# Token block: windowed attention, gated recurrence, residual projection and seven-product feed-forward

A Trainium2 kernel in Tile, and a series of changes to it. Each change is traced through the code, then its result is given.

In the token projections and the feed-forward the kernel splits each fp32 operand into an F32R high part and a remainder and forms a product from three matmuls. `phase1` walks four chunks of token tiles with twenty weight columns each, and calls lists of steps for the recurrence, the normalization and the modulation. `phase2` runs windowed attention in pairs of heads, `phase3a` projects and adds the residual, and `phase4` and `phase5` compute the feed-forward with a seven-product block scheme. SBUF and PSUM tiles come from pools whose tags rotate over `bufs` slots, and DRAM scratch tiles such as `self.h2s` carry data between phases. `self.store` queues a write that the next `self.step()` issues, and the framework derives the semaphore waits between accesses to a tile from the order in which the code accesses it.

## The inputs

The reference program's inputs, by name, type and shape:

~~~text
x_prompt: float32 [1, 128, 1024]
x_sample: float32 [1, 2048, 1024]
cache_k: float32 [1, 1, 128, 8, 64]
cache_v: float32 [1, 1, 128, 8, 64]
state_lru: float32 [1, 1, 2, 512]
c: float32 [1, 1024]
c_ctx: float32 [1024]
w_mod: float32 [1, 1024, 6144]
b_mod: float32 [1, 6144]
norm1: float32 [1, 1024]
norm2: float32 [1, 1024]
w_in: float32 [1, 1024, 2560]
w_out: float32 [1, 1024, 1024]
rpb: float32 [1, 8, 15, 31]
conv_w: float32 [1, 4, 512]
conv_b: float32 [1, 512]
lru_a: float32 [1, 2, 512]
lru_wr: float32 [1, 2, 8, 64, 64]
lru_br: float32 [1, 2, 512]
lru_wi: float32 [1, 2, 8, 64, 64]
lru_bi: float32 [1, 2, 512]
w_gate: float32 [1, 1024, 2816]
w_up: float32 [1, 1024, 2816]
w_down: float32 [1, 2816, 1024]
norm_final: float32 [1024]
~~~

## The kernel

This version passes the check below. Parts that the changes do not touch are left out, as marked.

~~~python
from contextlib import ExitStack
import concourse.bass as bass
import concourse.tile as tile
from concourse import mybir
F32 = mybir.dt.float32
F32R = mybir.dt.float32r
BF16 = mybir.dt.bfloat16
AF = mybir.ActivationFunctionType
OP = mybir.AluOpType
PSUM = bass.MemoryType.PSUM
DRAM = bass.MemoryType.DRAM
D = 1024
NTOK = 2176
NT = 17
KT = 8
NFF = 22
EPS = 1e-6
NEG = -1e30
P_C, P_N1, P_N2, P_CW, P_CB, P_LA, P_BR, P_BI, P_ST, NP = 0, 16, 24, 32, 48, 52, 60, 68, 76, 84
ROWS = [(0, 12, 4, 0), (4, 16, 0, 1), (12, 16, 0, 1), (20, 12, 0, 2)]
COLS = [(0, 24, 8, 0), (8, 32, 0, 1), (24, 32, 0, 1), (40, 24, 0, 2)]
UPCHUNKS = [list(range(6, 12)), list(range(12, 17)), list(range(0, 6))]
PAIRS = [(6, 7), (8, 9), (10, 11), (12, 13), (14, 15), (16, 1), (2, 3), (4, 5)]
KC = [(0, 4), (4, 8), (8, 11)]
PASSES = [(0, 5), (2, 3, 6), (1, 4)]
T_ROWS = [12, 16, 12]
T_COLS = [24, 32, 24]
# ... lines 28 to 34 left out
MOFF, MW = mask_offsets()
def f32(ap):
    return ap.bitcast(F32)
def spans(tiles, i, j):
    out = []
    for n, t in enumerate(tiles):
# ... lines 41 to 48 left out
class Body:
    def __init__(self, tc, A):
        self.tc, self.nc, self.A = tc, tc.nc, A
        self.late = []
    def pool(self, name, side=None, space=None):
        kw = dict(name=name, bufs=1, reuse_waits="tile")
        if side is not None:
            kw["side"] = side
        if space is not None:
            kw["space"] = space
            if space == DRAM:
                kw.pop("reuse_waits")
        return self.tc.alloc_tile_pool(**kw)
    def store(self, dst, src):
        self.late.append((dst, src))
    def step(self):
        for dst, src in self.late:
            self.nc.sync.dma_start(dst, src)
        self.late = []
    def b1(self):
        return self.ps.tile([128, 512], F32, name="b1", bufs=4)
    def b2(self):
        return self.ps.tile([128, 1024], F32, name="b2", bufs=2)
    def mm(self):
        return self.ps.tile([128, 512], F32, name="mm", bufs=4)
    def ax(self):
        return self.ps.tile([128, 512], F32, name="ax", bufs=4)
    def bank(self):
        return self.ps.tile([128, 512], F32, name="pp", bufs=8)
    def split(self, hi, lo, src, he, le):
        if he == "act":
            self.nc.scalar.activation(hi, src, AF.Copy)
        elif he == "dve":
            self.nc.vector.tensor_copy(hi, src)
        else:
            self.nc.gpsimd.tensor_scalar(hi, src, 1.0, 0.0, op0=OP.mult, op1=OP.add)
        e = self.nc.vector if le == "dve" else self.nc.gpsimd
        e.tensor_sub(lo, src, f32(hi))
    def weight(self, pool, src, tag, rawtag, bufs, he, le, rawbufs=2, width=1024):
        raw = pool.tile([128, width], F32, name=rawtag, bufs=rawbufs)
        self.nc.sync.dma_start(raw, src)
        hi = pool.tile([128, width], F32R, name=tag + "h", bufs=bufs)
        lo = pool.tile([128, width], F32R, name=tag + "l", bufs=bufs)
        self.split(hi, lo, raw, he, le)
        return hi, lo
    def rstd(self, pool, x, junk):
        nc = self.nc
        ss = pool.tile([128, 4], F32, name="ss", bufs=3)
# ... lines 97 to 100 left out
    def setup(self):
# ... lines 102 to 105 left out
        self.qs = dp.tile([4, 2, 128, NTOK], F32R, name="qs_s")
        self.ks = dp.tile([4, 2, 128, 2304], F32R, name="ks_s")
        self.vr = dp.tile([2048, 512], F32, name="vr_s")
        self.vs = dp.tile([4, 8, 128, 512], F32, name="vs_s")
        self.vctx = dp.tile([128, 512], F32, name="vctx_s")
        self.lrs = dp.tile([4, 128, 4, NTOK], F32, name="lrs_s")
        self.mix = dp.tile([8, 128, NTOK], F32, name="mix_s")
        self.x2s = dp.tile([NT, 128, D], F32, name="x2_s")
        self.acts = dp.tile([NT, 128, NFF, 128], F32, name="act_s")
        self.tw = [dp.tile([11, 128, n], F32, name=f"tw{i}_s") for i, n in enumerate((1024, 512))]
        self.asum = dp.tile([8, 2, 128, 11, 128], F32, name="as_s")
        self.us = dp.tile([9, 3, 128, 512], F32, name="u_s")
        self.gs = dp.tile([4, 1024], F32, name="g_s")
        self.h2s = dp.tile([8, 128, NTOK], F32, name="h2_s")
        self.tzs = dp.tile([8, 128, 512], F32, name="tz_s")
        self.prm = cp.tile([128, NP], F32, name="prm")
        nc.sync.dma_start(self.prm, A["prm"])
        self.ident = cp.tile([128, 128], F32, name="ident")
        nc.sync.dma_start(self.ident, A["ident"])
        self.mhalf = cp.tile([128, 1], F32, name="mhalf")
        nc.vector.memset(self.mhalf, -0.5)
        self.A1 = cp.tile([128, 8, 2], F32, name="A1")
        self.B1 = cp.tile([128, 8, 2], F32, name="B1")
        self.A2 = cp.tile([128, 8, 2], F32, name="A2")
        self.B2 = cp.tile([128, 8, 2], F32, name="B2")
        self.st = cp.tile([128, 8], F32, name="st")
        self.bstate = cp.tile([128, 4], F32, name="bstate")
        self.c8 = cp.tile([128, 8], F32, name="c8")
        self.nc8 = cp.tile([128, 8], F32, name="nc8")
        self.c16 = cp.tile([128, 8], F32, name="c16")
        self.carry = cp.tile([128, 4], F32, name="carry")
        self.sc = cp.tile([128, 8, 32], F32, name="sc")
# ... lines 138 to 142 left out
    def adaln_load(self, b, k, wp):
        t = []
        for h in range(2):
            wm = wp.tile([128, 1024], F32, name="wm", bufs=4)
# ... lines 147 to 149 left out
        return t
    def adaln_part(self, ps, wm, k, first, last):
        for g in range(4):
            self.nc.tensor.matmul(ps[32 * g:32 * g + 32, :], self.sc[:, k, :],
                                  wm[g] if len(wm) == 4 else wm[g // 2][:, 512 * (g % 2):512 * (g % 2) + 512],
                                  start=first, stop=last)
    def adaln_steps(self, b, wp, ep, M):
        bm = ep.tile([128, 640], F32, name="eg", bufs=3)[:, :512]
        self.nc.sync.dma_start(bm, self.A["bm"][b])
        for q in range(4):
            w = [self.adaln_load(b, 2 * q + i, wp) for i in range(2)]
            yield
            ps = self.ax()
            for i in range(2):
                self.adaln_part(ps, w[i], 2 * q + i, i == 0, i == 1)
            yield
            self.nc.vector.tensor_add(M, ps, bm if q == 0 else M)
            if q < 3:
                yield
        yield
        t = self.columns(M)
        yield
        for r in range(2):
            self.keep_row(2 * b - 2 + r, M, 2 * b - 2, r)
        if b == 1:
            self.shift_cols(self.B2, t, 2)
        else:
            self.scale_cols(self.A2, t, 0, P_N2)
# ... lines 178 to 182 left out
    def shift_cols(self, dst, t, g0):
        for g in range(2):
            self.nc.vector.tensor_copy(dst[:, 4 * g:4 * g + 4, :], t[:, :, g0 + g, 0:2])
# ... lines 186 to 195 left out
    def grow(self, dst, i):
        s = self.gs[i:i + 1, :]
        self.nc.sync.dma_start(dst, bass.AP(tensor=s.tensor, offset=s.offset, ap=[[0, 128], [1, D]]))
    def decay(self, wp):
        nc = self.nc
        a = self.prm[:, P_LA:P_LA + 8]
        e = wp.tile([128, 8], F32, name="dk_e")
        z = wp.tile([128, 8], F32, name="dk_z")
        z2 = wp.tile([128, 8], F32, name="dk_z2")
        s = wp.tile([128, 8], F32, name="dk_s")
# ... lines 206 to 224 left out
    def normed(self, xp, x, bufs):
        xh = xp.tile([128, D], F32, name="xh", bufs=bufs)
# ... lines 227 to 244 left out
    def phase1(self):
# ... lines 246 to 251 left out
        self.Mg = hp.tile([128, 512], F32, name="Mg")
# ... lines 253 to 255 left out
        R, W = {}, {}
        def raw_weights(i):
            if i < len(seq):
                R[i] = wp.tile([128, 1024], F32, name="wr", bufs=3)
                nc.sync.dma_start(R[i], A["win"][seq[i]])
        def weights(i, he="dve"):
            if i < len(seq):
                hi = wp.tile([128, 1024], F32R, name="wh", bufs=3)
                lo = wp.tile([128, 1024], F32R, name="wl", bufs=3)
                self.split(hi, lo, R.pop(i), he, "gp")
                W[i] = hi, lo
        def load_x(t):
            x = xp.tile([128, D], F32, name="x", bufs=2)
# ... lines 269 to 272 left out
        hf = xp.tile([128, KT, 640], F32, name="hf")
        M0 = ep.tile([128, 640], F32, name="eg", bufs=3)[:, :512]
        bm = ep.tile([128, 640], F32, name="eg", bufs=3)[:, :512]
        ps = self.ax()
        xt, wm, xh = {}, {}, {}
        def prep0(t):
            rs = self.rstd(xp, xt[t], xp.tile([128, D], F32, name="xh", bufs=1))
            nc.vector.tensor_scalar(xt[t], xt[t], rs, None, op0=OP.mult)
# ... lines 281 to 283 left out
        def load_x0(t):
            if t < 2:
                xt[t] = load_x(t)
            else:
                xt[t] = wp.tile([128, 1024], F32, name="wr", bufs=3)
                nc.sync.dma_start(xt[t], A["x"][128 * t:128 * t + 128, :])
        def load_w(k):
# ... lines 291 to 294 left out
            for g in range(4):
                i = 4 * k - 8 + g
                w = f32(hp.tile([128, 640], F32R, name=("hh%d" if i < 8 else "hl%d") % (i % 8)))[:, :512]
# ... lines 298 to 329 left out
        self.gwh = lp.tile([128, 16, 128], F32R, name="gwh")
        self.gwl = lp.tile([128, 16, 128], F32R, name="gwl")
        graw = []
        for i in range(2):
            graw.append(xp.tile([128, 1024], F32, name="wm", bufs=4))
# ... lines 335 to 338 left out
        def cached_keys():
            ck = ep.tile([128, 640], F32, name="eg", bufs=3)[:, :512]
            nc.sync.dma_start(ck, A["ckT"])
            ckh = ep.tile([128, 640], F32R, name="eh", bufs=2)[:, :512]
            ckl = ep.tile([128, 640], F32R, name="el", bufs=2)[:, :512]
# ... lines 344 to 346 left out
        def split_chunk(c):
            n = 640 if c == 0 else 512
            hi, lo = [], []
            for k in range(KT):
                h = hp.tile([128, 640], F32R, name=f"hh{k}")
                l = hp.tile([128, 640], F32R, name=f"hl{k}")
                if c == 0:
                    for r, a, b in ((1, 0, 128), (0, 128, 640)):
                        x, sc, sh = hf[:, k, a:b], self.A1[:, k, r:r + 1], self.B1[:, k, r:r + 1]
                        if k % 2:
                            nc.scalar.activation(x, x, AF.Identity, scale=sc, bias=sh)
                        else:
                            nc.vector.tensor_scalar(x, x, sc, sh, op0=OP.mult, op1=OP.add)
                self.split(h[:, :n], l[:, :n], hfs[c][:, k, :n], "dve" if c == 0 and k % 2 == 0 else "act",
                           "gp" if c == 0 and k % 2 else "dve")
                hi.append(h)
                lo.append(l)
            return hi, lo
# ... lines 365 to 367 left out
        for c in range(4):
            nt = len(chunks[c])
            n = 128 * nt
            pcs = [(0, 384), (384, 640)] if c == 0 else [(0, 512)]
            pre = {i: [] for i in range(21)}
            side = {i: [] for i in range(21)}
            late = {i: [] for i in range(21)}
            lru = {i: [] for i in range(21)}
            for m in range(4):
                t = 1 + (3 if c == 3 else 4) * m
                u = self.lru(c, m)
                nx = lambda u=u: next(u, None)
                for dt, order in ((0, 1), (1, 1), (2, 3), (3, 3), (4, 4), (5, 0), (5, 2)):
                    lru[t + dt].append((order, m, nx))
                late[t + 1].append(nx)
                late[t + 2].append(nx)
            for i in lru:
                side[i] += [f for _, _, f in sorted(lru[i], key=lambda z: z[:2])]
            if c < 3:
                xl, xs = [], []
                for j, t in enumerate(chunks[c + 1]):
                    i = 4 + 4 * j
                    side[max(0, i - 4)].append(lambda t=t, xl=xl: xl.append(load_x(t)))
                    side[i].append(lambda xl=xl, xs=xs: xs.append(self.normed(xp, xl.pop(0), 1)))
                    def turn(xs=xs, j=j, c=c):
                        if j == 0:
                            hfs[c + 1] = xp.tile([128, KT, 640], F32, name="hf")
                        hfn = hfs[c + 1]
                        g = self.modulate_steps(xs.pop(0), hfn[:, :, 128 * j:128 * j + 128], self.A1, self.B1, 0,
                                                self.ax)
                        next(g)
                        xs.append(g)
                    late[i + 1].append(turn)
                    side[i + 2].append(lambda xs=xs: next(xs.pop(0), None))
            if c in (1, 2):
                ad = self.adaln_steps(c, xp, ep, self.Mg)
                nx = lambda ad=ad: next(ad, None)
                for i in range(4):
                    side[4 * i + 1].append(nx)
                    late[4 * i + 2].append(nx)
                    side[4 * i + 3].append(nx)
                late[16].append(nx)
                side[17].append(nx)
                for h in range(4 * c - 4, 4 * c):
                    for q in range(4):
                        side[4 * (h % 4) + q + 2].append(lambda h=h, q=q: self.toeplitz(h, (2 * q, 2 * q + 1)))
            if c == 0:
                side[0].append(lambda: gate_weights(0))
                side[1].append(lambda: gate_weights(1))
                side[4].append(cached_keys)
            else:
                for G in (2 * c - 2, 2 * c - 1):
                    for w in range(4):
                        side[2 * w + G % 2].append(lambda G=G, w=w: self.v_window(G, w))
            if c == 3:
# ... lines 423 to 428 left out
                side[1].append(early)
                side[14].append(lambda: self.load_keys(0))
                side[16].append(early_b)
                for i, (G, w) in enumerate([(G, w) for G in (6, 7) for w in range(4)]):
                    side[18 + i // 4].append(lambda G=G, w=w: self.v_window(G, w))
            for i in range(20):
                self.step()
                if i == 0 and c == 0:
                    hi, lo = split_chunk(0)
                    weights(1)
                    raw_weights(3)
                weights(20 * c + i + 2)
                raw_weights(20 * c + i + 4)
                for f in pre[i]:
                    f()
                if pend is not None:
                    pend()
                m = i % 4
                wh, wl = W.pop(20 * c + i)
                if i in range(12, 16):
                    if m == 0:
# ... lines 450 to 458 left out
                    def pend(c=c, vps=vps, m=m):
                        if m == 3:
                            for j, t in enumerate(chunks[c]):
                                self.v_out(ep, t, vps[j])
# ... lines 463 to 470 left out
                    def pend(c=c, i=i, m=m, ps=ps, pcs=pcs, n=n):
                        if i < 4:
                            self.xb_out(lp, c, m, ps, pcs)
                        elif i < 8:
                            self.q_out(ep, c, m, ps, pcs)
                        elif i < 12:
                            self.k_out(ep, c, m, ps, pcs)
                        else:
                            self.y_out(ep, c, m, ps, pcs, n)
# ... lines 480 to 491 left out
    def toeplitz(self, h, qrs):
        r = self.A["rpb"]
        for qr in qrs:
            src = bass.AP(tensor=r.tensor, offset=r.offset + h * 23 * 47 + (7 - qr) * 47,
                          ap=[[1, 16], [47, 16], [1, 32]])
            self.nc.sync.dma_start(self.tzs[h, 16 * qr:16 * qr + 16].rearrange("p (i j) -> p i j", j=32), src)
    def q_out(self, ep, c, m, ps, pcs):
        nc = self.nc
        qh = ep.tile([128, 640], F32R, name="eh", bufs=2)
        ql = ep.tile([128, 640], F32R, name="el", bufs=2)
        qf = ep.tile([128, 640], F32, name="eg", bufs=3)
# ... lines 503 to 517 left out
    def store_k(self, m, h, l, col, n):
        for z, t in enumerate((h, l)):
            self.store(f32(self.ks[m, z, :, col:col + n]), f32(t))
    def k_out(self, ep, c, m, ps, pcs):
        nc = self.nc
        kh = ep.tile([128, 640], F32R, name="eh", bufs=2)
        kl = ep.tile([128, 640], F32R, name="el", bufs=2)
# ... lines 525 to 527 left out
        if c == 0:
            kc = ep.tile([128, 128], F32, name="kc")
# ... lines 530 to 535 left out
    def v_out(self, ep, t, ps):
        nc = self.nc
        v = ep.tile([128, 640], F32, name="eg", bufs=3)[:, :512]
# ... lines 539 to 548 left out
    def xb_out(self, lp, c, m, ps, pcs):
        nc = self.nc
        x = lp.tile([128, 648], F32, name=f"xb{m}")
# ... lines 552 to 565 left out
        if c < 3:
            h = lp.tile([128, 4], F32, name=f"halo{m}", bufs=2)
            nc.vector.tensor_copy(h, last)
            self.halo[m] = h
    def y_out(self, ep, c, m, ps, pcs, n):
        nc = self.nc
        g = ep.tile([128, 640], F32, name="eg", bufs=3)
# ... lines 573 to 576 left out
    def lru(self, c, m):
# ... lines 578 to 585 left out
        xc = lp.tile([128, 640], F32, name="xc", bufs=2)
# ... lines 587 to 595 left out
        xh = lp.tile([128, 640], F32R, name="xch")
        xl = lp.tile([128, 640], F32R, name="xcl")
# ... lines 598 to 608 left out
        def sigmoids(d, g):
            dst = lp.tile([128, 640], F32, name="rg" if g == 0 else "ig", bufs=2)
# ... lines 611 to 614 left out
        def inputs(d):
            nc.gpsimd.tensor_mul(it[d][:, :L], it[d][:, :L], xc[:, :L])
# ... lines 617 to 626 left out
        for d in range(2):
            col = 4 * d + m
            a = at[d] = lp.tile([128, 640], F32, name="ag", bufs=2)
            nc.scalar.activation(a[:, :L], rt[d][:, :L], AF.Exp, scale=self.c8[:, col:col + 1])
            s = lp.tile([128, 640], F32, name="sg", bufs=2)
# ... lines 632 to 642 left out
        h = lp.tile([128, 640], F32, name="sg", bufs=2)
# ... lines 644 to 657 left out
    def backward(self, bp):
# ... lines 659 to 661 left out
        T = {}
        def load(i):
            if i < len(seq):
                m, s0, n = seq[i]
                T[i] = []
                for j, bufs in ((0, 3), (2, 4)):
                    t = bp.tile([128, 2, 512], F32, name=f"bk{j}", bufs=bufs)
# ... lines 669 to 693 left out
    def split_wo(self, pool, raw, k, he="dve", le="dve"):
        h = pool.tile([128, D], F32R, name=f"woh{k}")
        l = pool.tile([128, D], F32R, name=f"wol{k}")
        self.split(h, l, raw, he, le)
        self.wo[k] = (h, l)
    def att_early(self):
# ... lines 700 to 702 left out
        self.msk = tp.tile([128, MW], BF16, name="msk")
# ... lines 704 to 706 left out
    def att_more(self):
        self.te = self.pool("attb", side="right")
        self.ql, self.nql = [self.te.tile([128, 2, 512], F32R, name=f"ql{i}") for i in range(3)], 0
# ... lines 710 to 716 left out
    def load_values(self, p):
        v = self.VC[p] = self.ta.tile([128, 256], F32, name="vc", bufs=2)
        for i, src in enumerate((self.A["cv"], self.vctx)):
            self.nc.sync.dma_start(v[:, 128 * i:128 * i + 128], src[:, 128 * p:128 * p + 128])
    def load_bias(self, p):
        for h in range(2):
            T = self.TZ[p, h] = self.te.tile([128, 16, 32], F32, name="tz", bufs=4)
            self.nc.sync.dma_start(T.rearrange("p i j -> p (i j)"), self.tzs[2 * p + h])
    def load_keys(self, p):
        for h in range(2):
            k = self.K[p, h] = self.ta.tile([128, 2304], F32R, name=f"k{h}", bufs=2)
            for z in range(2):
                self.nc.sync.dma_start(f32(k[64 * z:64 * z + 64]), f32(self.ks[p, z, 64 * h:64 * h + 64]))
    def load_rows(self, p, rb):
# ... lines 731 to 733 left out
        q = tp.tile([128, 2, 512], F32R, name="q", bufs=3)[:, :, :nq]
# ... lines 735 to 739 left out
        if not ctx:
            row0, nr = ROWS[rb][:2]
            for G in range(row0 // 4, (row0 + nr) // 4):
                if (p, G) not in self.V:
                    v = self.V[p, G] = tp.tile([128, 4, 128], F32, name="vg", bufs=8)
# ... lines 745 to 747 left out
    def phase2(self):
# ... lines 749 to 754 left out
        K, TZ, Q, V, MO, BT = self.K, self.TZ, self.Q, self.V, {}, {}
        msk, VC = self.msk, self.VC
        bts = [tp.tile([128, 640], F32, name=f"bt{i}") for i in range(4)]
# ... lines 758 to 789 left out
        def scores(u):
# ... lines 791 to 797 left out
            S = self.b2()
# ... lines 799 to 807 left out
            P[u] = tp.tile([128, 640], F32, name="pt", bufs=5)
            SM[u] = tp.tile([128, 4], F32, name="sm", bufs=7)
# ... lines 810 to 818 left out
        def probs_T(u):
# ... lines 820 to 822 left out
            T = PT[u] = tp.tile([128, 640], F32, name="pT", bufs=4)
# ... lines 824 to 837 left out
        def values(blk):
            p, rb, cb = blk
            off, ng, w4 = geom(blk)
            O = self.b1()
            T = [PT.pop((blk, h)) for h in range(2)]
# ... lines 843 to 852 left out
            if (p, rb) not in MO:
                MO[p, rb] = tp.tile([128, 512], F32, name="mo", bufs=3)
# ... lines 855 to 863 left out
        def rest():
# ... lines 865 to 868 left out
            for i in range(len(ks) + 1):
                if i < len(ks):
                    raw[i] = bp.tile([128, 2, 512], F32, name="bk2", bufs=4).rearrange("p a b -> p (a b)")
# ... lines 872 to 878 left out
        LA = 4
        done, opened = None, False
        for i in range(nu + LA + 1):
# ... lines 882 to 905 left out
            if i + 2 < nu:
                bias(*units[i + 2])
            if i >= LA and i - LA < nu:
                probs_T(units[i - LA])
            if done is not None:
                values(done)
                done = None
            if i >= LA and i - LA < nu and units[i - LA][1] == 1:
                done = units[i - LA][0]
            if i == nu + 0:
                self.split_mix(1)
            if i % 2 and not opened:
                try:
                    next(rest)
                except StopIteration:
                    bp.release()
                    self.opened()
                    opened = True
        if done is not None:
            values(done)
        self.step()
        tp.release()
# ... lines 928 to 930 left out
    def opened(self):
        self.oe = self.pool("ope")
        self.M, self.raw = {}, {}
        self.load_mix(1)
        self.raw_wo = {k: self.oe.tile([128, D], F32, name="x", bufs=3) for k in (1, 2, 3)}
        for k in (1, 2, 3):
            self.nc.sync.dma_start(self.raw_wo[k], self.A["w_out"][128 * k:128 * k + 128, :])
    def load_mix(self, t):
        raw = self.raw[t] = self.oe.tile([128, KT, 128], F32, name="mr")
        self.nc.sync.dma_start(raw, self.mix[:, :, 128 * t:128 * t + 128].rearrange("k p n -> p k n"))
    def split_mix(self, t):
        mh = self.oe.tile([128, KT, 128], F32R, name="mh", bufs=2)
        ml = self.oe.tile([128, KT, 128], F32R, name="ml", bufs=2)
        self.split(mh, ml, self.raw.pop(t), "act", "dve")
        self.M[t] = mh, ml
    def phase3a(self):
        nc, A = self.nc, self.A
        self.ps = self.pool("psum3", space=PSUM)
        tiles = list(range(1, NT)) + [0]
        alt = tiles[::2]
        M, X = self.M, {}
        self.hp = self.pool("hpa", side="right")
        self.sg = self.pool("stg", side="right")
        op = self.pool("op", side="right")
        self.load_mix(tiles[1])
        for k in (1, 2, 3):
            self.split_wo(op, self.raw_wo[k], k, "act", "gp" if k == 2 else "dve")
        g1 = [op.tile([128, D], F32, name=f"g1{r}") for r in range(2)]
        for r in range(2):
            self.grow(g1[r], r)
        def load_x(t):
            X[t] = self.oe.tile([128, D], F32, name="x", bufs=3)
            nc.sync.dma_start(X[t], A["x"][128 * t:128 * t + 128, :])
        def product(t):
            mh, ml = M.pop(t)
            ps = [self.bank() for _ in range(2)]
            for i, k in enumerate((4, 5, 6, 7, 0, 1, 2, 3)):
                wh, wl = self.wo[k]
                for j in range(2):
                    s = slice(512 * j, 512 * j + 512)
                    nc.tensor.matmul(ps[j], mh[:, k], wh[:, s], start=(i == 0), stop=False)
                    nc.tensor.matmul(ps[j], mh[:, k], wl[:, s], start=False, stop=False)
                for j in range(2):
                    s = slice(512 * j, 512 * j + 512)
                    nc.tensor.matmul(ps[j], ml[:, k], wh[:, s], start=False, stop=(i == KT - 1))
            return ps
        def residual(t, ps):
            r = 1 if t == 0 else 0
            x2 = (self.sg if t in alt else op).tile([128, D], F32, name="x2", bufs=1)
            for j in range(2):
                s = slice(512 * j, 512 * j + 512)
                nc.vector.tensor_mul(x2[:, s], ps[j], g1[r][:, s])
            nc.gpsimd.tensor_add(x2, x2, X.pop(t))
            self.store(self.x2s[t], x2)
            return self.normed(op, x2, 2) if t else x2
        def norm(t, xh):
            r = 1 if t == 0 else 0
            h2 = (self.sg if t in alt else op).tile([128, KT, 128], F32, name="h2", bufs=1)
            if t == 0:
                yield
                rs = self.rstd(self.sg, xh, h2.rearrange("p k n -> p (k n)"))
                nc.vector.tensor_scalar(xh, xh, rs, None, op0=OP.mult)
                yield
            for _ in self.modulate_steps(xh, h2, self.A2, self.B2, r, self.bank):
                if t == 0:
                    yield
            self.store(self.h2s[:, :, 128 * t:128 * t + 128].rearrange("k p n -> p k n"), h2)
        load_x(tiles[0])
        prev = None
        for i, t in enumerate(tiles):
            self.step()
            if i + 1 < NT:
                load_x(tiles[i + 1])
                self.split_mix(tiles[i + 1])
            if i + 2 < NT:
                self.load_mix(tiles[i + 2])
            ps = product(t)
            if t == 0:
                self.first_weights()
                self.token_sum(self.first, 1)
            xh = residual(t, ps)
            if prev is not None:
                for _ in norm(*prev):
                    pass
            prev = t, xh
            if i == 9:
                early = self.early_ffn()
            if i >= 9:
                next(early, None)
            if i == 13:
                self.token_operand(self.first, 0, self.hp)
            elif i == 14:
                self.early_sums(self.first)
            elif i == 15:
                self.token_operand(self.first, 1, self.hp)
        self.step()
        self.last_norm = norm(*prev)
        next(self.last_norm)
        op.release()
        self.oe.release()
        self.wop.release()
    def stage_tokens(self, tiles):
        half = 64 * len(tiles)
        c0 = 128 * tiles[0]
        st = half, {}
        for i, j in ((0, 0), (1, 0), (0, 1), (1, 1)):
            t = self.sg.tile([128, 4, 384], F32, name=f"st{i}{j}")
            src = self.h2s[4 * i:4 * i + 4, :, c0 + half * j:c0 + half * j + half]
            self.nc.sync.dma_start(t[:, :, :half], src.rearrange("k p n -> p k n"))
            st[1][i, j] = t[:, :, :half]
            yield st
    def early_sums(self, st):
        half, x = st
        t = self.sg.tile([128, 4, 384], F32, name="stt")[:, :, :half]
        self.nc.gpsimd.tensor_sub(t, x[0, 1], x[0, 0])
        x["T1"] = t
        self.nc.gpsimd.tensor_sub(x[0, 1], x[1, 1], x[0, 1])
    def token_sum(self, st, op):
        half, x = st
        if op == 1:
            self.nc.vector.tensor_sub(x[0, 0], x[1, 1], x["T1"])
        elif op == 3:
            (self.nc.vector if st is self.first else self.nc.gpsimd).tensor_sub(x[0, 0], x[1, 0], x[0, 0])
    def token_operand(self, st, op, pool):
        half, x = st
        src = ((0, 0), "T1", (0, 0), (1, 1), (0, 1), (1, 0), (0, 0))[op]
        hi = pool.tile([128, 4, 384], F32R, name=f"b{op}h")
        lo = pool.tile([128, 4, 384], F32R, name=f"b{op}l")
        self.split(hi[:, :, :half], lo[:, :, :half], x[src], "act",
                   "gp" if op == 5 or op == 1 and st is not self.first else "dve")
        self.B[op] = hi, lo
    def early_ffn(self):
        self.B, self.wraw = {}, {}
        g = self.stage_tokens(UPCHUNKS[0])
        for n in range(2):
            self.first = next(g)
            yield
        self.load_pair(0)
        yield
        for n in range(2):
            self.first = next(g)
            yield
        self.load_pair(1)
        yield
    def load_pair(self, n):
# ... lines 1076 to 1080 left out
        for i in range(2):
            t = self.hp.tile([128, D], F32, name="wr", bufs=4)
            self.nc.sync.dma_start(t, self.A[w][2 * p + i])
            self.wraw[n].append(t)
    def first_weights(self):
        self.W0 = [self.sg.tile([128, 512], F32R, name="w0" + z) for z in "hl"]
        self.split(*self.W0, self.wraw[0][0][:, :512], "act", "dve")
        self.S1 = self.sg.tile([128, 512], F32, name="s1")
        r2 = self.wraw[0][1]
        self.nc.vector.tensor_add(self.S1, r2[:, :512], r2[:, 512:])
    def phase4(self):
        nc = self.nc
        fp = self.pool("ffn")
        W, SM = {}, {}
        nj = 66 * 7
        LA = 7
        def sums(j):
# ... lines 1098 to 1104 left out
            t = SM[j] = fp.tile([128, 512], F32, name="su", bufs=3)
# ... lines 1106 to 1111 left out
            else:
                nc.vector.tensor_sub(t, a11, a21)
        def make(j):
            if j >= nj:
                return
            n, pos = divmod(j, 7)
            r1, r2 = self.wraw[n]
            src = {0: r1[:, :512], 5: r1[:, 512:], 6: r2[:, 512:]}.get(pos)
            hi = fp.tile([128, 512], F32R, name="wh", bufs=9)
            lo = fp.tile([128, 512], F32R, name="wl", bufs=9)
            self.split(hi, lo, SM[j] if src is None else src, "act", "dve" if pos in (0, 5) or j == 1 else "gp")
            W[j] = hi, lo
            if pos == 6:
                self.wraw.pop(n)
                self.load_pair(n + 2)
        SM[1] = self.S1
        W[0] = self.W0
        for j in range(LA):
            if j:
                make(j)
# ... lines 1132 to 1136 left out
        for c, tiles in enumerate(UPCHUNKS):
            half = 64 * len(tiles)
            c0 = 128 * tiles[0]
            G = {}
            nxt = None
            for q in range(22):
                n = 22 * c + q
                up = q % 2
                if q == 4 and c < 2:
                    for nxt in self.stage_tokens(UPCHUNKS[c + 1]):
                        pass
                if q == 8 and c < 2:
                    self.early_sums(nxt)
                if c == 2 and q == 2:
                    self.sg.release()
                    self.down_early()
                P = {}
                O = [fp.tile([128, 768], F32, name="ua" if up else "gt", bufs=2) for _ in range(2)]
                for pos in range(7):
                    self.step()
                    j = 7 * n + pos
                    sums(j + LA + 2)
                    make(j + LA)
                    ps = P[pos] = self.bank()[:, :half]
                    ah, al = W.pop(j)
# ... lines 1162 to 1175 left out
                    if pos == 0:
                        s1 = fp.tile([128, 384], F32, name="s1", bufs=2)[:, :half]
                        nc.scalar.activation(s1, ps, AF.Copy)
                    elif pos == 2:
                        u = fp.tile([128, 384], F32, name="u", bufs=2)[:, :half]
# ... lines 1181 to 1198 left out
                if not up:
                    G = O
        self.step()
        fp.release()
    def store_acts(self, f, tiles, x):
        n = len(tiles)
        self.store(self.acts[tiles[0]:tiles[0] + n, :, f].rearrange("t p n -> p t n"),
# ... lines 1206 to 1211 left out
    def load_job(self):
# ... lines 1213 to 1217 left out
        if kind == "S":
            for k in (c, c + 11):
                raw.append(self.hp.tile([128, D], F32, name="wr", bufs=4))
                self.nc.sync.dma_start(raw[-1], wd[128 * k:128 * k + 128, :])
        else:
# ... lines 1223 to 1229 left out
            for i in (0, 2):
                n = min(2, k1 - k0 - i)
                t = self.hp.tile([128, D], F32, name="wr", bufs=4).rearrange("p (i n) -> p i n", i=2)[:, :n]
# ... lines 1233 to 1235 left out
    def t_tile(self, p, c):
        slot = {0: 0, 5: 1, 2: 2, 3: 0, 6: 1, 1: 2, 4: 0}[p]
        if slot < 2 and c == 2:
            pool, name, shape = self.hp, f"b{slot}", [128, 4, 384]
        else:
            pool = self.ep if slot == 0 and c == 0 else self.fp
            name, shape = f"t{slot}{c}", [128, KC[c][1] - KC[c][0], 512]
        hi, lo = (pool.tile(shape, F32R, name=name + z) for z in "hl")
        if shape[2] == 384:
            hi, lo = (t.rearrange("p a b -> p (a b)").rearrange("p (f n) -> p f n", f=3) for t in (hi, lo))
        self.T[p, c] = hi, lo
    def run_job(self):
# ... lines 1248 to 1275 left out
        i = c - KC[k][0]
        self.split(hi[:, i], lo[:, i], b22, "act", "gp" if c % 2 else "dve")
        yield
        yield
        self.load_job()
    def down_early(self):
        self.ep = self.pool("wde", side="right")
        self.fp = None
        self.units = PAIRS + [(0,)]
        nu = len(self.units)
        self.E = [(0, 0, 0, 0), (0, 0, 2, 0), (0, 0, 2, 5), (0, 0, 1, 0), (0, 0, 0, 5), (0, 0, 1, 5)]
        self.E += [(a, u, c, p) for a, ps in enumerate(PASSES) for u in range(nu - (a == 1))
                   for c in range(3) for p in ps if a or u]
        self.jobs = [("T", p, c) for p, c in ((0, 0), (0, 2), (5, 2), (0, 1), (5, 0), (5, 1))]
        self.jobs += [("S", 0, i) for i in range(11)]
        self.jobs += [("T", p, c) for ps in ((3, 6), (1, 4)) for c in range(3) for p in ps]
        self.T, self.raws, self.nload = {}, [], 0
        self.R, self.O, self.nr, self.nld = {}, {}, 0, 0
    def ring(self, m):
        pool = (self.ep, self.fp)[self.nr // 5 % 2]
        self.nr += 1
        return pool.tile([128, 4, 128], F32, name="ra", bufs=5)[:, :m]
    def load_act(self, upto):
        while self.nld <= min(upto, len(self.E) - 1):
            a, u, c, p = self.E[self.nld]
            self.nld += 1
            k0, k1 = KC[c]
            us = self.units[u]
            def block(i, j):
                t = self.R[a, u, c, i, j] = self.ring(k1 - k0)
                self.nc.sync.dma_start(t, self.acts[us[i], :, 11 * j + k0:11 * j + k1])
            if a == 0 or len(us) == 1:
                block(0, 0 if p in (0, 1) else 1)
            elif a == 1 and p == 2:
                for i, j in ((1, 0), (1, 1), (0, 0), (0, 1)):
                    block(i, j)
                self.R[a, u, c, "S1"] = self.ring(k1 - k0)
            elif a == 2:
                t = self.R[a, u, c, p] = self.ring(k1 - k0)
                self.nc.sync.dma_start(t, self.asum[u, 0 if p == 1 else 1, :, k0:k1])
    def make_act(self, j):
        if j >= len(self.E):
            return
        a, u, c, p = self.E[j]
        k0, k1 = KC[c]
        v, g, R = self.nc.vector, self.nc.gpsimd, self.R
        if a == 0 or len(self.units[u]) == 1:
            x = R.pop((a, u, c, 0, 0 if p in (0, 1) else 1))
        elif a == 1:
            a11, a12, a21, a22 = (R[a, u, c, i, k] for i in range(2) for k in range(2))
            s1 = R[a, u, c, "S1"]
            if p == 2:
                v.tensor_add(s1, a21, a22)
                g.tensor_sub(a21, a11, a21)
                v.tensor_sub(a11, s1, a11)
                self.store(self.asum[u, 0, :, k0:k1], s1)
                x = a11
            elif p == 3:
                g.tensor_sub(a12, a12, a11)
                self.store(self.asum[u, 1, :, k0:k1], a12)
                x = a21
            else:
                x = a22
        else:
            x = R.pop((a, u, c, p))
        pool, bufs = (self.ep, 4) if j % 6 < 4 else (self.fp, 2)
        hi, lo = (pool.tile([128, 4, 128], F32R, name="a" + z, bufs=bufs)[:, :k1 - k0] for z in "hl")
        le = "gp" if (p in (3, 5, 4) or p == 6 and c == 1) and j > 5 else "dve"
        self.split(hi, lo, x, "act", le)
        self.O[j] = hi, lo
    def down_first(self, at):
# ... lines 1347 to 1349 left out
        if at in (4, 5, 8, 9, 11, 12):
            if at in (8, 11):
                self.job = self.run_job()
            next(self.job, None)
        if at in (10, 12, 13):
            self.make_act({10: 0, 12: 1, 13: 2}[at])
    def grow_half(self, dst, i, j):
        r = self.gs[i:i + 1, 512 * j:512 * j + 512]
        self.nc.sync.dma_start(dst, bass.AP(tensor=r.tensor, offset=r.offset, ap=[[0, 128], [1, 512]]))
    def phase5(self):
# ... lines 1360 to 1362 left out
        LA = 4
        E, units = self.E, self.units
        lo, hi = slice(0, 512), slice(512, 1024)
        g2 = fp.tile([128, 512], F32, name="g2")
        self.grow_half(g2, 2, 0)
        self.load_act(5)
        gc = fp.tile([128, 512], F32, name="tq")
        TX, TP, TQ, U, X, J = {}, {}, {}, {}, {}, {}
        def small(name, bufs=1):
            return fp.tile([128, 512], F32, name=name, bufs=bufs)
        def unit_start(a, u):
# ... lines 1374 to 1382 left out
            elif len(us) == 2:
                x = fp.tile([128, 2 * D], F32, name=f"t1{u % 2}h")
                w = fp.tile([128, 2 * D], F32, name=f"t1{u % 2}l")
# ... lines 1386 to 1390 left out
            if a == 2 and u == 0:
                self.grow_half(g2, 2, 1)
                t = self.hp.tile([128, 1536], F32, name="b1h")
# ... lines 1394 to 1397 left out
            if a == 2 and u == 7:
                t = self.hp.tile([128, 1536], F32, name="b1l")
# ... lines 1400 to 1402 left out
        def half_residual(u, t, c, g):
            v.tensor_mul(c, c, g)
            nc.gpsimd.tensor_add(TX[u], TX[u], c)
            self.store(self.x2s[t, :, lo], TX.pop(u))
        def done(a, u, p, ps):
            us = units[u]
            if p == 0:
                TP[u] = small("tp")
                nc.scalar.activation(TP[u], ps, AF.Copy)
                self.store(self.us[u, 0], TP[u])
            elif p == 5:
                c = small("tc")
                v.tensor_add(c, ps, TP.pop(u))
                half_residual(u, us[0], c, g2 if len(us) == 2 else gc)
            elif p == 2:
                v.tensor_add(TQ[u], ps, TQ[u])
                self.store(self.us[u, 1], TQ[u])
            elif p == 3:
                TP[u] = small("tp")
                v.tensor_add(TP[u], ps, TQ.pop(u))
                self.store(self.us[u, 2], TP[u])
            elif p == 6:
                c = small("tc")
                v.tensor_add(c, ps, TP.pop(u))
                half_residual(u, us[1], c, g2)
            elif len(us) == 1:
                if p == 4:
                    last(X[u], U[u], ps)
            elif p == 1:
                w = U[u]
                v.tensor_add(w[:, hi], ps, w[:, hi])
                v.tensor_add(w[:, lo], ps, w[:, lo])
            else:
                w = U[u]
                v.tensor_mul(w[:, hi], w[:, hi], g2)
                nc.gpsimd.tensor_add(X[u][1][:, hi], X[u][1][:, hi], w[:, hi])
                v.tensor_add(w[:, lo], ps, w[:, lo])
                v.tensor_mul(w[:, lo], w[:, lo], g2)
                nc.gpsimd.tensor_add(X[u][0][:, hi], X[u][0][:, hi], w[:, lo])
                finals.extend([(us[1], X[u][1], J[u]), (us[0], X[u][0], w)])
# ... lines 1443 to 1448 left out
        def last(x2, c, ps):
# ... lines 1450 to 1457 left out
            for s in (lo, hi):
                v.scalar_tensor_tensor(x2[:, s], x2[:, s], ss[:, 2:3], self.nf[:, s], op0=OP.mult, op1=OP.mult)
                nc.sync.dma_start(A["y"][0:128, s], x2[:, s])
        nb = next(j for j, e in enumerate(E) if e[0] == 1)
        nc2 = next(j for j, e in enumerate(E) if e[0] == 2)
        at = {0: 1, 1: 1, 2: 1}
        at.update({6 + 4 * i: 1 for i in range(11)})
        at.update({nb + d: 1 for d in (-4, -3, -1, 0, 2, 3)})
        at.update({nc2 + d: 1 for d in (-7, -6, -4, -3, -1, 0)})
        jobs, P, finals, ready = [], {}, [], []
        self.t_tile(5, 0)
        self.make_act(3)
        for j, (a, u, c, p) in enumerate(E):
            self.step()
            first = j == 0 or E[j - 1][:2] != (a, u)
            if first:
                unit_start(a, u)
            if j:
                self.make_act(j + LA - 1)
            self.load_act(j + LA - 1 + (6 if a != 1 and j + LA < nb else 5 if a else 4 if j < nb - LA else 2))
            if j in at:
                jobs.append(self.run_job())
            for g in list(jobs):
                if next(g, self) is self:
                    jobs.remove(g)
            if ready:
                write(*ready.pop(0))
            if finals:
                final(*finals.pop(0))
            ah, al = self.O.pop(j)
            th, tl = self.T[p, c]
# ... lines 1489 to 1491 left out
            if key not in P:
                P[key] = [self.bank(), 0]
            bank = P[key]
            n = 22 if single and a == 2 else 11
            for i in range(m):
                nc.tensor.matmul(bank[0], ah[:, i], th[:, i], start=bank[1] == 0, stop=False)
                nc.tensor.matmul(bank[0], ah[:, i], tl[:, i], start=False, stop=False)
                bank[1] += 1
                nc.tensor.matmul(bank[0], al[:, i], th[:, i], start=False, stop=bank[1] == n)
            if bank[1] == n:
                P.pop(key)
                done(a, u, p, bank[0])
            if a == 2 and single and c == 0 and p == 4:
                self.ss = fp.tile([128, 4], F32, name="ss", bufs=3)
                junk = small("tp")
                nc.scalar.activation(junk, X[u][:, lo], AF.Square, accum_out=self.ss[:, 0:1])
        self.step()
        self.step()
        fp.release()
        self.ep.release()
        self.hp.release()
        self.ps.release()
    def run(self, upto=9):
# ... lines 1515 to 1593 left out
OUTS = {"y": (NTOK, D), "kT": (512, 128), "v": (128, 512), "st": (128, 8)}
def build(arrays, upto=9):
    import concourse.bacc as bacc
    nc = bacc.Bacc("TRN2", target_bir_lowering=False, num_devices=1)
    A = {k: nc.dram_tensor(f"in_{k}", v.shape, F32 if v.dtype.itemsize == 4 else BF16, kind="ExternalInput").ap() for k, v in arrays.items()}
    for k, s in OUTS.items():
        A[k] = nc.dram_tensor(f"out_{k}", s, F32, kind="ExternalOutput").ap()
# ... lines 1601 to 1615 left out
~~~

## The check

Each version is built for the chip and then run in the instruction-level simulator with its race detector on. The run must end, and the outputs must be finite and agree with the reference within bounds. A version can fail by a data race (a PSUM bank conflict among them), a semaphore race, a deadlock, NaN or inf, wrong values, a read of memory that it has not written, or a refusal by the build. The simulator fills memory that was never written with NaN and refuses most reads of bytes that still belong to an earlier tile. Tile gives a tile its slot at its first write; tiles of one tag take their slots in the order in which the code first writes them, while other ready work may be reordered; a deadlock over slots is found when the kernel is built.

## Change 1, to the kernel above

~~~diff
--- before.py
+++ after.py
@@ -946,7 +946,7 @@
     def phase3a(self):
         nc, A = self.nc, self.A
         self.ps = self.pool("psum3", space=PSUM)
-        tiles = list(range(1, NT)) + [0]
+        tiles = [1] + list(range(6, NT)) + list(range(2, 6)) + [0]
         alt = tiles[::2]
         M, X = self.M, {}
         self.hp = self.pool("hpa", side="right")
@@ -1005,9 +1005,6 @@
             if i + 2 < NT:
                 self.load_mix(tiles[i + 2])
             ps = product(t)
-            if t == 0:
-                self.first_weights()
-                self.token_sum(self.first, 1)
             xh = residual(t, ps)
             if prev is not None:
                 for _ in norm(*prev):
@@ -1017,12 +1014,15 @@
                 early = self.early_ffn()
             if i >= 9:
                 next(early, None)
-            if i == 13:
+            if i == 12:
                 self.token_operand(self.first, 0, self.hp)
-            elif i == 14:
-                self.early_sums(self.first)
+            elif i in (13, 14):
+                self.early_sums(self.first, i - 13)
             elif i == 15:
                 self.token_operand(self.first, 1, self.hp)
+                self.first_weights()
+            elif i == 16:
+                self.token_sum(self.first, 1)
         self.step()
         self.last_norm = norm(*prev)
         next(self.last_norm)
@@ -1039,12 +1039,14 @@
             self.nc.sync.dma_start(t[:, :, :half], src.rearrange("k p n -> p k n"))
             st[1][i, j] = t[:, :, :half]
             yield st
-    def early_sums(self, st):
+    def early_sums(self, st, i):
         half, x = st
+        if i:
+            self.nc.gpsimd.tensor_sub(x[0, 1], x[1, 1], x[0, 1])
+            return
         t = self.sg.tile([128, 4, 384], F32, name="stt")[:, :, :half]
         self.nc.gpsimd.tensor_sub(t, x[0, 1], x[0, 0])
         x["T1"] = t
-        self.nc.gpsimd.tensor_sub(x[0, 1], x[1, 1], x[0, 1])
     def token_sum(self, st, op):
         half, x = st
         if op == 1:
@@ -1057,7 +1059,7 @@
         hi = pool.tile([128, 4, 384], F32R, name=f"b{op}h")
         lo = pool.tile([128, 4, 384], F32R, name=f"b{op}l")
         self.split(hi[:, :, :half], lo[:, :, :half], x[src], "act",
-                   "gp" if op == 5 or op == 1 and st is not self.first else "dve")
+                   "gp" if op == 5 or op == (3 if st is self.first else 1) else "dve")
         self.B[op] = hi, lo
     def early_ffn(self):
         self.B, self.wraw = {}, {}
@@ -1119,7 +1121,7 @@
             src = {0: r1[:, :512], 5: r1[:, 512:], 6: r2[:, 512:]}.get(pos)
             hi = fp.tile([128, 512], F32R, name="wh", bufs=9)
             lo = fp.tile([128, 512], F32R, name="wl", bufs=9)
-            self.split(hi, lo, SM[j] if src is None else src, "act", "dve" if pos in (0, 5) or j == 1 else "gp")
+            self.split(hi, lo, SM[j] if src is None else src, "act", "dve" if pos in (0, 5) else "gp")
             W[j] = hi, lo
             if pos == 6:
                 self.wraw.pop(n)
@@ -1145,8 +1147,8 @@
                 if q == 4 and c < 2:
                     for nxt in self.stage_tokens(UPCHUNKS[c + 1]):
                         pass
-                if q == 8 and c < 2:
-                    self.early_sums(nxt)
+                if q in (8, 10) and c < 2:
+                    self.early_sums(nxt, q // 2 - 4)
                 if c == 2 and q == 2:
                     self.sg.release()
                     self.down_early()
~~~

The change keeps tile 1 first in phase3a, moves tiles 6 to 16 ahead of tiles 2 to 5, splits early_sums into two calls, and moves several splits to other engines. Two things are to be checked: whether T1 is formed from x[0, 1] before that block is overwritten, and whether each staged block is loaded before the token_operand, early_sums or token_sum call that reads it.

In `early_sums`, the call with 0 issues `self.nc.gpsimd.tensor_sub(t, x[0, 1], x[0, 0])` into the separate `stt` tile. The call with 1 issues `self.nc.gpsimd.tensor_sub(x[0, 1], x[1, 1], x[0, 1])` and returns. `phase3a` makes them at `i` 13 and 14, `phase4` at `q` 8 and 10. The read precedes the write in code order on one tracked tile, so T1 comes from the staged block.

`next(early, None)` stands before the reading calls in each body. It loads block (0, 0) at 9, (1, 0) at 10, weight pair 0 at 11, (0, 1) at 12 and (1, 1) at 13. Operand 0 reads (0, 0) at 12, the sums read (0, 1) at 13 and (1, 1) at 14, `first_weights` reads pair 0 at 15, and `token_sum` overwrites (0, 0) only at 16. Tile 11 has index 6, goes through `norm` at 7 and is stored by the `self.step()` of 8, before any staging. `phase4` stages all four blocks at `q == 4`. The splits moved to gpsimd read `sg` tiles in SBUF.

Verdict: it passes the check.

Result: the version passed the check.

## Change 2, on top of change 1

~~~diff
--- before.py
+++ after.py
@@ -1010,18 +1010,18 @@
                 for _ in norm(*prev):
                     pass
             prev = t, xh
-            if i == 9:
+            if i == 8:
                 early = self.early_ffn()
-            if i >= 9:
+            if i >= 8:
                 next(early, None)
-            if i == 12:
+            if i == 11:
                 self.token_operand(self.first, 0, self.hp)
-            elif i in (13, 14):
-                self.early_sums(self.first, i - 13)
-            elif i == 15:
+            elif i in (12, 13):
+                self.early_sums(self.first, i - 12)
+            elif i == 14:
                 self.token_operand(self.first, 1, self.hp)
                 self.first_weights()
-            elif i == 16:
+            elif i == 15:
                 self.token_sum(self.first, 1)
         self.step()
         self.last_norm = norm(*prev)
~~~

The change starts early_ffn one phase3a iteration sooner and moves the token_operand, early_sums, first_weights and token_sum calls forward with it. Two things are to be checked: whether the self.h2s stores for tiles 6 to 11 are issued before stage_tokens reads those columns, and whether each generator step has loaded its st block or wraw entry before the call that uses it.

In the version it starts from, `tiles = [1] + list(range(6, NT)) + list(range(2, 6)) + [0]` puts tiles 6 to 11 at indices 1 to 6. `norm(*prev)` handles a tile one index later and queues its `self.h2s` store, so tile 11 is queued at 7. `self.step()` opens index 8 and issues that store; `next(early, None)` follows in the same body. Both are sync DMAs, and the Trainium skill's page "DMA: Bandwidth & Descriptors" says that a shared queue does not order them. `self.h2s` is a tracked tile, so each load waits for the completion of the earlier stores to its columns.

The generator loads (0, 0) at 8, (1, 0) at 9, pair 0 at 10, (0, 1) at 11, (1, 1) at 12 and pair 1 at 13. Operand 0 reads (0, 0) at 11. `early_sums` reads (0, 1) at 12 and (1, 1) at 13. At 14 operand 1 reads T1, and `first_weights` reads `self.wraw[0]`. `token_sum` reads (1, 1) and T1 at 15. Each reader stands after its load.

Verdict: it passes the check.

Result: the version passed the check.

## Change 3, to the kernel above

~~~diff
--- before.py
+++ after.py
@@ -398,16 +398,16 @@
                         next(g)
                         xs.append(g)
                     late[i + 1].append(turn)
-                    side[i + 2].append(lambda xs=xs: next(xs.pop(0), None))
+                    pre[i + 2].append(lambda xs=xs: next(xs.pop(0), None))
             if c in (1, 2):
                 ad = self.adaln_steps(c, xp, ep, self.Mg)
                 nx = lambda ad=ad: next(ad, None)
                 for i in range(4):
-                    side[4 * i + 1].append(nx)
+                    (side[4 * i] if i else pre[0]).append(nx)
                     late[4 * i + 2].append(nx)
                     side[4 * i + 3].append(nx)
-                late[16].append(nx)
-                side[17].append(nx)
+                late[18].append(nx)
+                side[19].append(nx)
                 for h in range(4 * c - 4, 4 * c):
                     for q in range(4):
                         side[4 * (h % 4) + q + 2].append(lambda h=h, q=q: self.toeplitz(h, (2 * q, 2 * q + 1)))
@@ -1326,7 +1326,7 @@
             s1 = R[a, u, c, "S1"]
             if p == 2:
                 v.tensor_add(s1, a21, a22)
-                g.tensor_sub(a21, a11, a21)
+                v.tensor_sub(a21, a11, a21)
                 v.tensor_sub(a11, s1, a11)
                 self.store(self.asum[u, 0, :, k0:k1], s1)
                 x = a11
@@ -1360,7 +1360,7 @@
         nc, A = self.nc, self.A
         fp = self.fp = self.pool("down")
         v = nc.vector
-        LA = 4
+        LA = 5
         E, units = self.E, self.units
         lo, hi = slice(0, 512), slice(512, 1024)
         g2 = fp.tile([128, 512], F32, name="g2")
@@ -1464,17 +1464,18 @@
         at.update({6 + 4 * i: 1 for i in range(11)})
         at.update({nb + d: 1 for d in (-4, -3, -1, 0, 2, 3)})
         at.update({nc2 + d: 1 for d in (-7, -6, -4, -3, -1, 0)})
-        jobs, P, finals, ready = [], {}, [], []
+        jobs, P, finals, ready, full = [], {}, [], [], []
         self.t_tile(5, 0)
         self.make_act(3)
         for j, (a, u, c, p) in enumerate(E):
             self.step()
             first = j == 0 or E[j - 1][:2] != (a, u)
+            self.make_act(j + LA - 1)
+            self.load_act(j + LA - 1 + (4 if j + LA < nb else 2 if j + LA < nc2 else 5))
+            while full:
+                done(*full.pop(0))
             if first:
                 unit_start(a, u)
-            if j:
-                self.make_act(j + LA - 1)
-            self.load_act(j + LA - 1 + (6 if a != 1 and j + LA < nb else 5 if a else 4 if j < nb - LA else 2))
             if j in at:
                 jobs.append(self.run_job())
             for g in list(jobs):
~~~

The change moves modulate and adaln_steps calls to other slots in phase 1, raises LA to 5 in phase5, reorders make_act and load_act before unit_start, and adds a full list. Two things are to be checked: whether the ra ring and the ah/al slots suffice for the new lookaheads without a circular wait, and whether done still runs once for every completed bank.

`ring` alternates five `ra` slots in `self.ep` with five in `self.fp`. In pass 0 each entry takes one tile: entry `j + 8` takes the slot of entry `j - 2`, already split. In pass 1 three entries share five tiles, and loads reach `j + 6`. When that is a `p == 2` entry, the triple two back ended at `j + 2`, made two iterations earlier, and `make_act(j + 3)` has already written the preceding `s1`. In pass 2 at most five loaded tiles await their split. `ah` and `al` have 4 + 2 slots, so entry `j + 4` takes that of `j - 2`, whose matmuls stand in an earlier iteration. Every slot is freed by earlier code, so no circle closes. `self.load_act(5)` covers entry 4 at `j` 0.

`full` is a new local, and the diff's only other use of it is the `while` that pops. `done(a, u, p, bank[0])` stays beside `P.pop(key)` under `if bank[1] == n:`, once per bank.

The `tensor_sub` moved to `v` keeps its place, so it still reads `a11` before the overwrite. In phase 1, the second modulation call moves from `side[i + 2]` to `pre[i + 2]`, still one slot after `turn` in `late[i + 1]`. `adaln_steps` keeps its 4 × 3 + 2 = 14 calls, in rising slots up to 19 of `range(20)`.

Verdict: it passes the check.

Result: the version passed the check.

## Change 4, on top of change 1

~~~diff
--- before.py
+++ after.py
@@ -1047,6 +1047,7 @@
         t = self.sg.tile([128, 4, 384], F32, name="stt")[:, :, :half]
         self.nc.gpsimd.tensor_sub(t, x[0, 1], x[0, 0])
         x["T1"] = t
+        self.nc.gpsimd.tensor_sub(x[0, 1], x[1, 1], x[0, 1])
     def token_sum(self, st, op):
         half, x = st
         if op == 1:
~~~

The change adds to the first-call path of early_sums a gpsimd subtraction that writes x[1, 1] minus x[0, 1] into x[0, 1]. Two things are to be checked: whether x["T1"] is computed from x[0, 1] before that block is overwritten, and whether x[0, 1] holds staged x[1, 1] minus staged x[0, 1] once both early_sums calls have run.

Call the staged blocks a for `x[0, 0]`, b for `x[0, 1]` and d for `x[1, 1]`. The path with `i` equal to 0 issues `self.nc.gpsimd.tensor_sub(t, x[0, 1], x[0, 0])`, sets `x["T1"] = t`, and only then reaches the added line. The read of b precedes its overwrite in code order on a tracked tile, so T1 holds b − a.

The added line leaves d − b in `x[0, 1]`; d is staged, because `next(early, None)` loads (1, 1) at `i` 13 before the call. At `i` 14 the second call enters `if i:` and issues the same `self.nc.gpsimd.tensor_sub(x[0, 1], x[1, 1], x[0, 1])` again. It computes d − (d − b) = b. Up to rounding, the block is back to its staged contents instead of d − b.

`token_operand` takes operand 4 from `(0, 1)`, so that factor is b instead of d − b. `phase4` repeats the pair of calls at `q` 8 and 10 for the other two chunks. Everything is written, finite and ordered, but the feed-forward sums built from operand 4 are wrong for every token chunk.

Verdict: it gives wrong values.

Result: the version gave wrong values.

~~~text
output 0 (1, 128, 1024): relative error 1.208e+00 (under 2e-2 is asked for); farthest at (0, 102, 415): -27.55836296081543 for 12.719503402709961
output 1 (1, 2048, 1024): relative error 1.240e+00 (under 2e-2 is asked for); farthest at (0, 214, 715): 12.515664100646973 for -24.851282119750977
output 2 (1, 1, 128, 8, 64): relative error 5.334e-07 (under 2e-2 is asked for); farthest at (0, 0, 43, 2, 33): -8.807147026062012 for -8.807159423828125
output 3 (1, 1, 128, 8, 64): relative error 5.322e-07 (under 2e-2 is asked for); farthest at (0, 0, 88, 6, 52): -9.180667877197266 for -9.180680274963379
output 4 (1, 1, 2, 512): relative error 3.175e-06 (under 2e-2 is asked for); farthest at (0, 0, 1, 430): 2.612545967102051 for 2.6125922203063965
~~~
